# A change to a kernel

A Trainium2 kernel in Tile. Each change is traced through the code before it is run; then its result is given, and at the end why.

## The inputs

From the reference program:

~~~python
D_MODEL = 1024
BATCH = 1
SEQ = 128
DEPTH = 2
DEC_BATCH = 1
DEC_SEQ = 128
PAST_LEN = 128
GRID_W = 64
N_BRANCH = 4
BRANCH_W = D_MODEL // N_BRANCH
CHUNK = 64
Q_BLOCK = 128
D_FF = 2816
N_MOD = 9
RMS_EPS = 1e-6
A_N = 64
A_HEADS = BRANCH_W // A_N
A_W = A_HEADS * A_N
A_LORA_W = 64
A_LORA_A = 64
A_LORA_G = 160
A_GN_EPS = 64e-5
A_SIZES = (A_W, A_W, A_W, A_LORA_W, A_LORA_W, A_LORA_A, A_LORA_A, A_LORA_G)
A_COLS = 3 * A_W + 2 * A_LORA_W + 2 * A_LORA_A + A_LORA_G
B_HEADS = 4
B_DK = BRANCH_W // (2 * B_HEADS)
B_DV = BRANCH_W // B_HEADS
B_LORA = 16
GLA_TAU = 16.0
B_QK = B_HEADS * B_DK
B_V = B_HEADS * B_DV
B_SIZES = (B_QK, B_QK, B_V, B_LORA, B_LORA, B_V)
B_COLS = 2 * B_QK + 2 * B_V + 2 * B_LORA
C_HEADS = 4
C_DK = BRANCH_W // C_HEADS
C_DV = BRANCH_W // C_HEADS
CONV_W = 3
C_QKV = C_HEADS * (2 * C_DK + C_DV)
C_V = C_HEADS * C_DV
C_SIZES = (C_QKV, C_V, C_HEADS, C_HEADS, C_HEADS, C_HEADS)
C_COLS = C_QKV + C_V + 4 * C_HEADS
D_HD = 64
~~~

## The kernel

This version passes the check below. Parts that the changes do not touch are left out, as marked.

~~~python
# ... lines 1 to 4 stand in the diff
import concourse.bass as bass
from concourse import mybir
F32 = mybir.dt.float32
F32R = mybir.dt.float32r
BF16 = mybir.dt.bfloat16
I32 = mybir.dt.int32
AF = mybir.ActivationFunctionType
ALU = mybir.AluOpType
AX = mybir.AxisListType
PSUM = bass.MemoryType.PSUM
DRAM = bass.MemoryType.DRAM
DEPTH = 2
D = 1024
DFF = 2816
NFF = DFF // 128
# ... lines 20 to 26 stand in the diff
    s = np.arange(128)[:, None]
    t = np.arange(128)[None, :]
    f = lambda m: np.asarray(m, np.float32)
    parts = {}
    parts["ident"] = f(s == t)
    parts["lt_le"] = np.concatenate([f(s < t), f(s <= t)], 1)
# ... lines 33 to 61 left out
    ch = np.arange(128) % 64
# ... lines 63 to 65 left out
    inv = (1.0 / (np.float32(10000.0) ** (np.arange(0, 32, 2, dtype=np.float32) / np.float32(32)))).astype(np.float32)
# ... lines 67 to 69 left out
    for k, v in parts.items():
        off[k] = (o, v.shape[1])
        o += v.shape[1]
    return (np.ascontiguousarray(np.concatenate(list(parts.values()), 1)), off, np.concatenate(rope, 1),
# ... lines 74 to 84 stand in the diff
        nc = self.nc
        E = ctx.enter_context
        self.cp = E(tc.tile_pool(name="cp", bufs=1))
        self.raw = E(tc.tile_pool(name="raw", bufs=RAW_BUFS))
        self.hl = E(tc.tile_pool(name="hl", bufs=HI_BUFS))
        self.hp = E(tc.tile_pool(name="hp", bufs=1))
        self.ad = E(tc.tile_pool(name="ad", bufs=1))
        self.sm = E(tc.tile_pool(name="sm", bufs=2))
        self.ps = E(tc.tile_pool(name="ps", bufs=2, space=PSUM))
        self.pw = E(tc.tile_pool(name="pw", bufs=2, space=PSUM))
        self.py = E(tc.tile_pool(name="py", bufs=2, space=PSUM))
        self.mr = None
        self.ch = 0
        self.dr = E(tc.tile_pool(name="dr", bufs=2, space=DRAM))
# ... lines 99 to 101 left out
        self.wg = self.cp.tile([128, CONSTB.shape[1]], BF16, name="wg")
        self.ident = self.C["ident"]
        self.ones = self.cp.tile([128, 128], F32, name="ones")
        nc.gpsimd.memset(self.ones, 1.0)
        self.zb = self.cp.tile([1, 128], BF16, name="zb")
# ... lines 107 to 112 stand in the diff
            nc.gpsimd.memset(pad[:, :, :, 129:130], 0.0)
    def col(self, v):
# ... lines 115 to 119 left out
    def mmt(self, name="mm"):
        return self.ps.tile([128, 512], F32, tag="mm", name=name)
    def wkt(self, name="wk"):
        return self.pw.tile([128, 512], F32, tag="wg" if self.ch else "wk", name=name)
    def act(self, out, in_, func, bias=0.0, scale=1.0, accum=None):
        kw = {} if accum is None else {"accum_out": accum}
        if isinstance(bias, float) and bias != 0.0:
            p0 = out.base_partition() if hasattr(out, "base_partition") else 0
            bias = self.col(bias)[p0:p0 + out.shape[0]]
        self.nc.scalar.activation(out, in_, func, bias=bias, scale=scale, **kw)
    def tt(self, out, a, b, op):
        self.nc.vector.tensor_tensor(out, a, b, op)
    def stt(self, out, a, s, b, op0, op1):
        self.nc.vector.scalar_tensor_tensor(out, a, s, b, op0, op1)
    def ts(self, out, a, s1, s2, op0, op1=ALU.bypass):
        if s2 is None:
            self.nc.vector.tensor_scalar(out, a, s1, None, op0)
        else:
            self.nc.vector.tensor_scalar(out, a, s1, s2, op0, op1)
    def mm(self, out, lhsT, rhs, start, stop):
        self.nc.tensor.matmul(out, lhsT, rhs, start=start, stop=stop)
    def tr(self, out, in_):
        p0 = in_.base_partition()
        n = in_.shape[0]
        self.nc.tensor.transpose(out, in_, self.ident[p0:p0 + n, p0:p0 + n])
# ... lines 145 to 158 stand in the diff
            w = n * nc_
            self.tc.cur_priority -= SPLIT
            self.split(hi[:, :w], lo[:, :w], raw[:, k0 * nc_:k0 * nc_ + w])
            self.tc.cur_priority += SPLIT
            return [p[:, :w].rearrange("p (k c) -> p k c", k=n) for p in (hi, lo)]
        return part
    def gemm(self, out2, wview, nkc, xhi, xlo, ncol=256, segs=None):
        nm = (ncol + 127) // 128
        step, sub = 1024 // ncol, 512 // ncol
        for k0 in range(0, nkc, step):
            nk = min(step, nkc - k0)
            if segs is None:
                srcs = [(0, wview[:, k0:k0 + nk, :])]
            else:
                srcs = [(o, wview[:, k0:k0 + nk, c0:c0 + n]) for o, c0, n in segs]
            part = self.wload(srcs, nk, ncol)
            for kk in range(0, nk, sub):
                n2 = min(sub, nk - kk)
                wh, wl = part(kk, n2)
                for m in range(nm):
                    o = out2[:, m * 256:(m + 1) * 256]
                    sl = slice(m * 128, (m + 1) * 128)
                    for k in range(n2):
                        kc = k0 + kk + k
                        self.mm(o, wh[:, k, sl], xhi[:, kc, :], start=(kc == 0 and m == 0), stop=False)
                        self.mm(o, wh[:, k, sl], xlo[:, kc, :], start=False, stop=False)
                        self.mm(o, wl[:, k, sl], xhi[:, kc, :], start=False,
                                stop=(kc == nkc - 1 and m == nm - 1))
    def params_g(self):
        self.G = self.cp.tile([128, 24 + 72 * DEPTH], F32, name="prm_g")
        self.nc.sync.dma_start(out=self.G, in_=self.ia["pk_g"])
        self.nc.sync.dma_start(out=self.ident, in_=self.ia["consts"][:, 0:128])
        self.bm = [self.G[:, 24 + 72 * l:96 + 72 * l] for l in range(DEPTH)]
# ... lines 192 to 194 left out
    def params(self):
        self.P = []
        for l in range(DEPTH):
            P = self.cp.tile([128, PRM], F32, name=f"prm{l}")
# ... lines 199 to 206 left out
    def load_x(self):
        self.xT = self.cp.tile([128, 8, 256], F32, name="xT")
        for h in range(2):
            self.nc.scalar.dma_start(out=self.xT[:, 4 * h:4 * h + 4], in_=self.ia["pk_x"][:, 4 * h:4 * h + 4])
    def cond(self):
        nc = self.nc
        self.cT = self.cp.tile([128, 8, 32], F32, name="cT")
        nc.gpsimd.memset(self.cT, 0.0)
        c = self.G[:, 0:16].rearrange("p (s k) -> p k s", s=2)
        th = self.cp.tile([128, 8, 2], F32, name="cth")
        self.act(th, c, AF.Tanh, scale=0.5)
# ... lines 218 to 262 stand in the diff
        gs = self.sm.tile([128, 8, 2], F32, tag="gs", name="gs")
        g = P[:, 46 + 8 * i:54 + 8 * i].unsqueeze(2).to_broadcast([128, 8, 2])
        self.stt(gs, m[:, 24 * i + 8:24 * i + 16, :], 1.0, g, ALU.add, ALU.mult)
        return gs, m[:, 24 * i:24 * i + 8, :]
    def gatecols(self, l, i):
        ga = self.sm.tile([128, 8, 2], F32, tag="ga", name="ga")
# ... lines 269 to 279 stand in the diff
            self.stt(y, t, 1.5, y, ALU.subtract, ALU.mult)
        return y
    def rstd(self):
        p = self.wkt("pss")
        acc = self.t("shf", [128, 2, 256], name="ssq")
# ... lines 285 to 302 left out
    def headnorm(self, x, n, scale, eps):
# ... lines 304 to 313 left out
        for o in range(0, n, 512):
            p = self.wkt("phr")
            for g in range(min(512, n - o) // 128):
                for e in range(2):
                    j = 2 * (o // 128 + g) + e
                    self.mm(p[64 * e:64 * e + 64, 128 * g:128 * g + 128], y[:, j:j + 1].to_broadcast([128, 64]),
                            self.ident, True, True)
            res.append(p)
        return res
    def adaln(self, l, i):
# ... lines 324 to 332 stand in the diff
            for k in range(8):
                self.tt(u[:, k], u[:, k], r, ALU.mult)
                for s in range(2):
                    c = slice(128 * s, 128 * s + 128)
                    self.act(hhi[:, k, c], u[:, k, c], AF.Identity, bias=sh[:, k, s:s + 1])
# ... lines 338 to 352 stand in the diff
            zhi = zp.tile([128, NFF, 256], F32R, name="zhi")
            zlo = zp.tile([128, NFF, 256], F32R, name="zlo")
            for j in range(NFF // 2):
                pg, pu = self.mmt("pg"), self.mmt("pu")
                self.gemm(pg, wi[:, :, 256 * j:256 * j + 256], 8, hhi, hlo)
                self.gemm(pu, wi[:, :, DFF + 256 * j:DFF + 256 * j + 256], 8, hhi, hlo)
                z = zp.tile([128, 512], F32, tag="z", name="z", bufs=2)
                self.act(z, pg, AF.Tanh, scale=0.5)
                self.stt(z, z, 1.0, pg, ALU.add, ALU.mult)
                self.tt(z, z, pu, ALU.mult)
                zv = z.rearrange("p (m t) -> p m t", m=2)
# ... lines 364 to 377 stand in the diff
                x = self.xT[:, k + m, s * 128:(s + 1) * 128]
                self.stt(x, p[:, m * 256 + s * 128:m * 256 + s * 128 + 128], ga[:, k + m, s:s + 1], x,
                         ALU.mult, ALU.add)
    def t(self, tag, shape, dtype=F32, name=None, bufs=None):
        pool = self.ad if tag in ("hsq", "shf", "pad") else self.mx
        return pool.tile(shape, dtype, tag=tag, name=name or tag, bufs=bufs)
    def mixing(self, l):
        hhi, hlo = self.adaln(l, 1)
# ... lines 386 to 409 stand in the diff
        self.act(pad[:, :, :, 1:129], p.rearrange("p (m s t) -> p m s t", m=2, s=2), AF.Copy)
        return pad
    def proj_a(self, l):
        P, d = self.P[l]
        w, (hhi, hlo) = self.win, self.h
# ... lines 415 to 428 left out
    def proj_c(self, l):
        P, _ = self.P[l]
        w, (hhi, hlo) = self.win, self.h
        self.QC = QC = self.t("QC", [128, 6, 2, 128])
# ... lines 433 to 448 left out
        w, (hhi, hlo) = self.win, self.h
# ... lines 450 to 452 left out
        self.act(sr, p, AF.Tanh, scale=0.5)
        self.stt(sr, sr, 1.0, p, ALU.add, ALU.mult)
        return sr
    def proj_t(self, l):
        nc = self.nc
        w, (hhi, hlo) = self.win, self.h
        self.VB = self.t("VB", [128, 2, 256])
        self.VD = self.t("VD", [128, 2, 128])
        self.SC = self.t("SC", [128, 2, 16])
        pt = [self.mmt("pT"), self.mmt("pT")]
        for k0 in range(0, 8, 2):
            part = self.wload([(0, w[:, k0:k0 + 2, B0 + 256:B0 + 512]), (256, w[:, k0:k0 + 2, D0 + 384:D0 + 512]),
                               (384, w[:, k0:k0 + 2, C0 + 1024:C0 + 1040])], 2, 400)
            for k in range(2):
                kc = k0 + k
                wh, wl = part(k, 1)
                for s in range(2):
                    o = pt[s][:, :400]
                    xh, xl = hhi[:, kc, s * 128:(s + 1) * 128], hlo[:, kc, s * 128:(s + 1) * 128]
                    self.mm(o, xh, wh[:, 0], start=(kc == 0), stop=False)
                    self.mm(o, xl, wh[:, 0], start=False, stop=False)
# ... lines 474 to 481 stand in the diff
        p = self.mmt("pB")
        self.gemm(p, w[:, :, B0:B0 + 256], 8, hhi, hlo)
        pv = p.rearrange("p (m s t) -> p m s t", m=2, s=2)
        self.act(self.QB[:, 0], pv[:, 0], AF.Copy, scale=32 ** -0.5)
        self.act(self.QB[:, 1], pv[:, 1], AF.Copy)
        self.SRB = self.proj_gate(B0 + 544, "SRB")
    def proj_d(self, l):
        w, (hhi, hlo) = self.win, self.h
        self.QD = self.t("QD", [128, 3, 2, 128])
        p = self.mmt("pD")
        self.gemm(p, w, 8, hhi, hlo, segs=[(64 * (2 * (h % 2) + h // 2), D0 + 64 * h, 64) for h in range(4)])
# ... lines 493 to 496 left out
    def rwkv_front(self, l):
# ... lines 498 to 504 left out
        gs = self.t("e4", [128, 4, 256], name="gs")
# ... lines 506 to 514 left out
        th = self.t("w1c", [128, 2, 128], name="thw")
# ... lines 516 to 523 left out
        self.act(sg, sg, AF.Tanh, scale=0.5)
        self.ts(sg, sg, 1.0, None, ALU.add)
        ta = self.t("b4", [128, 2, 512], name="ta")
        for d in range(2):
            p = self.wkt()
            for c in range(2):
                self.mm(p[:, 256 * c:256 * c + 256], aup[64 * d:64 * d + 64, 128 * c:128 * c + 128],
                        flat(PA[64 * d:64 * d + 64, 7]), True, True)
                self.act(ta[:, d, 256 * c:256 * c + 256], p[:, 256 * c:256 * c + 256], AF.Tanh, scale=0.5,
                         bias=dv[:, 20 + 2 * d + c:21 + 2 * d + c])
        KR = self.t("c4", [128, 2, 2, 256], name="KR")
# ... lines 535 to 537 left out
        for c in range(2):
            self.ts(krv[:, c], k[:, c], P[:, 14 + c:15 + c], None, ALU.mult)
            self.ts(kka[:, c], k[:, c], dv[:, 24 + c:25 + c], None, ALU.mult)
        rs, = self.headnorm(kr, 512, 1.0, 1e-6)
# ... lines 542 to 555 stand in the diff
        self.ts(sgd[0:32, 1], sgd[0:32, 1], 0.5, 0.5, ALU.mult, ALU.add)
# ... lines 557 to 561 left out
        self.gA = self.t("gA", [128, 512])
        self.act(self.gA, p, AF.Copy)
        self.SA = SA = self.t("S", [128, 4, 2, 4, 128], name="SA")
# ... lines 565 to 569 left out
        for d in range(2):
# ... lines 571 to 606 left out
                def prod(j, e):
                    p = self.wkt()
                    rows = slice(64 * e, 64 * e + 64)
                    for c in range(2):
                        self.mm(p[:, 256 * c:256 * c + 256], BK[rows, s, c, j], AR[rows, s, c], True, True)
                    return p.rearrange("p (c a t) -> p a c t", c=2, a=2)
# ... lines 613 to 638 left out
            fb = self.t("fb", [128, 2, 2, 128], bufs=2)
            for c in range(2):
                self.ts(BK[:, 0, c], BK[:, 0, c], el[:, c, 0:1], None, ALU.mult)
            p = self.wkt()
# ... lines 643 to 649 stand in the diff
            self.stt(bon[:, c], kds[:, c], P[:, 18 + c:19 + c], r[:, c], ALU.mult, ALU.mult)
        p = self.wkt()
        self.mm(p, C["bo"], bon.rearrange("p c s t -> p (c s t)"), True, True)
        self.tt(bon, p.rearrange("p (c s t) -> p c s t", c=2, s=2), v, ALU.mult)
    def yhead(self, y, s, h):
        c, e = h // 2, h % 2
        return y[64 * e:64 * e + 64, 256 * s + 128 * c:256 * s + 128 * c + 128]
# ... lines 657 to 663 stand in the diff
            for s in range(2):
                src = S[rows, 2 * d + s, 0, :, 32 * b:32 * b + 32]
# ... lines 666 to 683 stand in the diff
            tmp = self.t("itmp", [128, 144])
            tv = tmp[:, :n * m].rearrange("p (c t) -> p c t", c=n)
            a = L[:, j, j + 1:32].unsqueeze(1).to_broadcast([128, n, m])
# ... lines 687 to 701 stand in the diff
            p = self.wkt("sv")
            for s, h, c in sys:
                self.mm(p[rows, c], self.T[d][rows, 4 * s + h], U[rows, 2 * d + s, h], True, True)
            self.act(flat(rows, d), p[rows], AF.Copy)
        for n in range(4):
            i = n
            rows = slice(32 * i, 32 * i + 32)
# ... lines 709 to 715 left out
            rows = slice(32 * i, 32 * i + 32)
# ... lines 717 to 724 left out
        sf = self.t("sfin", [128, 256], bufs=1)
        self.act(sf, p[:, 0:256], AF.Copy)
        self.nc.sync.dma_start(out=dst, in_=sf)
    def rwkv_back(self, l):
        C = self.C
        P, dv = self.P[l]
        UA, SA = self.UA, self.SA
# ... lines 732 to 767 left out
    def delta_front(self, l):
        nc, ia, C = self.nc, self.ia, self.C
        P, dv = self.P[l]
        QC = self.QC
        S0 = self.t("S0", [128, 2, 2, 128], name="S0C")
        nc.sync.dma_start(out=S0, in_=ia["pk_c"][l].rearrange("p (d c v) -> p d c v", d=2, c=2))
        ab = P[:, 70:86]
# ... lines 775 to 777 left out
        VC = big[:, 2048:2560].rearrange("p (s c) -> p s c", s=2)
        for j in range(2):
            rs, = self.headnorm(QC[:, 2 * j:2 * j + 2].rearrange("p c s t -> p (c s t)"), 512, 1.0, 1e-6)
            rv = rs.rearrange("p (c s t) -> p c s t", c=2, s=2)
            for s in range(2):
                self.stt(KQ[:, s, :, 1 - j], QC[:, 2 * j:2 * j + 2, s], 1.0 if j else 0.125, rv[:, :, s], ALU.mult, ALU.mult)
        p = self.wkt()
        for s in range(2):
# ... lines 786 to 797 stand in the diff
        ea = self.t("ea", [128, 8])
        self.act(ea, ab[:, 0:8], AF.Exp)
        gx = self.t("gx", [128, 2, 8])
        gl = self.t("gl", [128, 2, 8])
        self.tt(gx, self.SC[:, :, 8:16], ab[:, 8:16].unsqueeze(1).to_broadcast([128, 2, 8]), ALU.add)
        self.act(gl, gx, AF.Abs)
        self.act(gl, gl, AF.Exp, scale=-1.0)
        self.act(gl, gl, AF.Ln, bias=1.0)
# ... lines 806 to 828 left out
        self.SD = SD = self.t("S", [128, 4, 2, 4, 128], name="SD")
        self.UD = UD = self.t("U", [128, 4, 4, 64], name="UD")
        hv = lambda p: p.rearrange("p (h t) -> p h t", h=4)
        for s in range(2):
# ... lines 833 to 846 left out
            for e in range(2):
                rows = slice(64 * e, 64 * e + 64)
# ... lines 849 to 852 left out
                pv = pg.rearrange("p (c j t) -> p j c t", c=2, j=2)
                for d in range(2):
                    for j in range(2):
                        self.tt(eh(SD[:, 2 * d + s, j], e), pv[:, j], eh(DM[d], e), ALU.mult)
            if s == 1:
                for d in range(2):
                    self.gather(SD, d)
# ... lines 860 to 866 stand in the diff
                        self.mm(p[:, 128 * c:128 * c + 128], EK[:, d, c, 0], S0[:, d, c], True, True)
                        self.mm(self.yC[:, 256 + 128 * c:384 + 128 * c], S0[:, d, c], EK[:, d, c, 1], False, False)
                    self.tt(U, VC[:, s], p[:, 0:256], ALU.subtract)
    def delta_back(self, l):
        P, dv = self.P[l]
        UD, SD = self.UD, self.SD
# ... lines 873 to 894 left out
        rv = rs.rearrange("p (s c t) -> p c s t", s=2, c=2)
# ... lines 896 to 902 left out
        up = self.t("upB", [128, 256])
        ab = self.t("kd", [128, 256], name="abB")
        self.S0B = S0 = self.t("S0B", [128, 2, 2, 128])
# ... lines 906 to 917 left out
        self.act(lb, lb, AF.Exp, scale=-1.0)
        self.act(lb, lb, AF.Ln, bias=1.0)
# ... lines 920 to 928 left out
    def gla(self, l):
# ... lines 930 to 936 left out
        for s in range(2):
# ... lines 938 to 951 left out
            for d in range(2):
# ... lines 953 to 966 left out
                for i, lv in enumerate(LVLS):
# ... lines 968 to 976 left out
                    if lv == 64:
                        p = self.wkt()
                        s0, t0 = 64 * su, 64 * tu
                        self.mm(p[s0:s0 + 64, 0:256], Z[:, o, s0:s0 + 64], zq, True, True)
                        self.act(AT[s0:s0 + 64, :, t0:t0 + 64], p[s0:s0 + 64, 0:256].rearrange("p (h t) -> p h t", h=4),
                                 AF.Copy)
                    elif lv == 32:
                        p = self.wkt()
# ... lines 985 to 991 stand in the diff
                        for b in range(4):
                            cs = slice(32 * b, 32 * b + 32)
                            self.mm(pc[cs, 64 * g:64 * g + 64], Z[:, o + i, cs], zq[:, :, 16 * b:16 * b + 16], True, True)
                        X = self.t("X", [128, 4, 16])
                        m0 = 32 + 16 * (5 * d + g)
# ... lines 997 to 1006 left out
            for d in range(2):
# ... lines 1008 to 1010 left out
                else:
# ... lines 1012 to 1022 stand in the diff
    def attention(self, l):
        nc, ia, C = self.nc, self.ia, self.C
        P, dv = self.P[l]
        QD = self.QD
# ... lines 1027 to 1032 left out
        KK = self.t("upB", [128, 256], name="KK")
# ... lines 1034 to 1045 left out
        yD = self.t("S0T", [128, 2, 2, 128], name="yoD")
        for s in range(2):
# ... lines 1048 to 1066 left out
            PT = []
            for kb in range(nk):
# ... lines 1069 to 1071 left out
                pt = self.t("cd"[kb] + "4", [128, 4, 128], name="PT")
                self.act(pt, p.rearrange("p (h t) -> p h t", h=4), AF.Copy)
                PT.append(pt)
            vs = [self.VD[:, 0]] if s == 0 else [cv, self.VD[:, 1]]
            p = self.wkt()
            for h in range(4):
                e, c, n = h % 2, h // 2, h // 2
# ... lines 1079 to 1085 stand in the diff
    def gate(self, m, j, th):
        w, (hhi, hlo) = self.win, self.h
        p = self.mmt("pg")
# ... lines 1089 to 1118 stand in the diff
        for j in range(4):
            self.split(ghi[:, 2 * j:2 * j + 2], glo[:, 2 * j:2 * j + 2], self.merged[:, 2 * j:2 * j + 2])
        ga = self.gatecols(l, 1)
        wo = self.ia["w_out"][l].rearrange("(k p) c -> p k c", p=128)
        for k, n in OUT_UNITS:
            p = self.mmt("po")
            self.gemm(p, wo[:, :, 128 * k:128 * (k + n)], 8, ghi, glo, ncol=128 * n)
            self.residual(p, k, n, ga)
    def finish(self):
# ... lines 1128 to 1149 stand in the diff
WEIGHTS = ["w_mod", "ffn_w_in", "ffn_w_out", "w_in", "w_branch", "w_out"]
OUTS = [("o_y", (128, 8, 256)), ("o_k", (DEPTH, 128, 128)), ("o_v", (DEPTH, 128, 128)),
        ("o_rwkv", (DEPTH, 2, 128, 256)), ("o_gla", (DEPTH, 2, 128, 256)), ("o_delta", (DEPTH, 2, 128, 256))]
def pack(i):
    f = lambda a: np.asarray(a)
    rows = lambda a: f(a).reshape(-1, 128)
    L = range(DEPTH)
# ... lines 1157 to 1161 left out
    P, A, B, C, D_ = [], [], [], [], []
# ... lines 1163 to 1175 left out
        S = np.zeros((128, 2, 2, 128), np.float32)
# ... lines 1177 to 1182 left out
        up = np.zeros((128, 256), np.float32)
        up[32:48, :128], up[48:64, 128:] = g("gla_alpha_up")
        st = f(i["state_gla"])[0, l]
        S = np.zeros((128, 2, 2, 128), np.float32)
# ... lines 1187 to 1192 left out
        S = np.zeros((128, 2, 2, 128), np.float32)
# ... lines 1194 to 1221 left out
    oa = {n: nc.dram_tensor("out_" + n, s, F32, kind="ExternalOutput").ap() for n, s in OUTS}
    with _tile.TileContext(nc, pool_alloc_mode="queue") as tc:
# ... lines 1224 to 1226 left out
~~~

## The check

Each version is built for the chip and then run in the instruction-level simulator with its race detector on. The run must end, and the outputs must be finite and agree with the reference within bounds. A version can fail by a data race, a semaphore race, a deadlock, NaN or inf, wrong values, a read of memory that it has not written, or a refusal by the build. The simulator fills memory that was never written with NaN and refuses most reads of bytes that still belong to an earlier tile. Tile gives a tile its slot at its first write; tiles of one tag take their slots in the order in which the code first writes them, while other ready work may be reordered; a deadlock over slots is found when the kernel is built.

## Change 1, to the kernel above

~~~diff
--- before.py
+++ after.py
@@ -1,4 +1,5 @@
 from contextlib import ExitStack
+from functools import partial
 import math
 import ml_dtypes
 import numpy as np
@@ -20,7 +21,6 @@
 OUT_UNITS = ((0, 2), (2, 2), (4, 2), (6, 1), (7, 1))
 LVLS = (64, 32, 16, 8, 4, 2, 1)
 RAW_BUFS, HI_BUFS = 3, 4
-PRIO = 0
 RW_C = 0.5 * math.exp(-0.5)
 A0, B0, C0, D0, G0 = 0, 1184, 1984, 3024, 3536
 def constants():
@@ -74,11 +74,15 @@
             np.concatenate(wg + [f(s == t)] + [-30000.0 * f(m) for m in (s > t, s < t)], 1).astype(ml_dtypes.bfloat16))
 CONSTS, COFF, ROPE, CONSTB = constants()
 NEG = CONSTB.shape[1] - 256
-ORDER = """proj_a rwkv_front gla_pre proj_t invA proj_d proj_b attention proj_c rwkv_back delta_front invC gla delta_back
-    m3 m0 m1 gates2 m2"""
-HIGH = 100000
+ORDER = """proj_a rwkv_front gla_pre proj_t invA proj_d proj_b attention proj_c rwkv_back delta_front invC gla
+    b30 b31 b32 b33 b00 b01 b02 b03 delta_back b10 b11 b12 b13 g20 g21 u20 g22 u21 g23 u22 u23"""
 SPLIT = 60
-KEEP = (6, 6, 6, 0)
+POOLQ = 0
+CP = "vvvvvvvvvppp"
+TAILA, TAILC = 22, 22
+PARTS = (((0, 1), (0, 2), (0, 3)), ((1, 0), (1, 1)), ((1, 2), (1, 3)), ())
+KEEP = (17, 17, 17, 0)
+MRAW, NQ = 16, 15
 class Net:
     def __init__(self, ctx, tc, ia, oa, dbg=None):
         self.tc, self.nc, self.ia, self.oa, self.dbg = tc, tc.nc, ia, oa, dbg or {}
@@ -107,6 +111,7 @@
         nc.gpsimd.memset(self.zb, 0.0)
         self.cols = {}
         self.npad = 0
+        self.nraw = self.tail = 0
         self.pads = [self.ad.tile([128, 2, 2, 130], F32, name=f"pad{i}") for i in range(2)]
         for pad in self.pads:
             nc.gpsimd.memset(pad[:, :, :, 0:1], 0.0)
@@ -145,14 +150,26 @@
     def split(self, hi, lo, src):
         self.act(hi, src, AF.Copy)
         self.tt(lo, src, hi.bitcast(F32), ALU.subtract)
+    def after(self, later, earlier):
+        self.tc.add_manual_dep(later.ins, earlier.ins.name,
+                               mybir.DependencyInfo(mybir.DependencyClass.NoSync, mybir.DependencyReason.DATA),
+                               reason="issue order")
+    def copy(self, eng, out, in_):
+        if eng == "a":
+            self.act(out, in_, AF.Copy)
+        else:
+            (self.nc.vector if eng == "v" else self.nc.gpsimd).tensor_copy(out, in_)
     def dump(self, name, ap):
         if name in self.dbg:
             self.nc.sync.dma_start(out=self.dbg[name], in_=ap)
     def wload(self, srcs, nk, nc_):
         raw = self.raw.tile([128, 1024], F32, tag="raw", name="raw")
         rv = raw[:, :nk * nc_].rearrange("p (k c) -> p k c", k=nk)
+        self.nraw += 1
+        if self.tail and self.nraw >= self.tail:
+            self.inverse_out()
         for o, v in srcs:
-            self.nc.sync.dma_start(out=rv[:, :, o:o + v.shape[2]], in_=v)
+            self.last_raw = self.nc.sync.dma_start(out=rv[:, :, o:o + v.shape[2]], in_=v)
         def part(k0, n):
             hi = self.hl.tile([128, 512], F32R, tag="hi", name="hi")
             lo = self.hl.tile([128, 512], F32R, tag="lo", name="lo")
@@ -218,45 +235,62 @@
         self.ts(th, th, 0.5, 0.5, ALU.mult, ALU.add)
         self.tt(self.cT[:, :, 0:2], th, c, ALU.mult)
         self.mod = [self.cp.tile([128, 72, 2], F32, name=f"mod{l}") for l in range(DEPTH)]
-    def mod_part(self, pool, l, q):
+    def mod_part(self, tiles, l, q):
         nc = self.nc
         w = self.ia["w_mod"][l].rearrange("(k p) c -> p k c", p=128)
         na = 2 if q < 4 else 1
-        acc = self.py.tile([128, 512], F32, tag="y", name="acc")
-        for k in range(8):
+        raws, acc = {}, []
+        def load(k, a):
+            raws[k, a] = tiles()
+            c0 = q * 2048 + a * 1024
+            for t in raws[k, a]:
+                n = t.shape[1]
+                nc.sync.dma_start(out=t, in_=w[:, k, c0:c0 + n])
+                c0 += n
+        def prod(k, a):
+            if not acc:
+                acc.append(self.py.tile([128, 512], F32, tag="y", name="acc"))
+            raw = raws.pop((k, a))
+            n = 1024 // len(raw) // 256
+            for j in range(4):
+                self.mm(acc[0][32 * j:32 * j + 32, 256 * a:256 * a + 256], self.cT[:, k, :],
+                        raw[j // n][:, 256 * (j % n):256 * (j % n) + 256], k == 0 and a == 0, k == 7 and a == na - 1)
+        def last():
+            row = self.sm.tile([128, 512], F32, tag="mrow", name="modrow", bufs=1)
+            self.act(row[:, :256 * na], acc[0][:, :256 * na], AF.Copy)
+            p = self.py.tile([128, 512], F32, tag="y", name="acct")
+            for c in range(2 * na):
+                self.tr(p[:, c * 128:(c + 1) * 128], row[:, c * 128:(c + 1) * 128])
             for a in range(na):
-                raw = pool.tile([128, 1024], F32, tag="mraw", name="mraw", bufs=6)
-                c0 = q * 2048 + a * 1024
-                nc.sync.dma_start(out=raw[:, :1024], in_=w[:, k, c0:c0 + 1024])
-                for j in range(4):
-                    self.mm(acc[32 * j:32 * j + 32, 256 * a:256 * a + 256], self.cT[:, k, :],
-                            raw[:, 256 * j:256 * j + 256], k == 0 and a == 0, k == 7 and a == na - 1)
-                yield
-        row = pool.tile([128, 512], F32, tag="mrow", name="modrow", bufs=2)
-        nc.vector.tensor_copy(row[:, :256 * na], acc[:, :256 * na])
-        p = self.py.tile([128, 512], F32, tag="y", name="acct")
-        for c in range(2 * na):
-            self.tr(p[:, c * 128:(c + 1) * 128], row[:, c * 128:(c + 1) * 128])
-        for a in range(na):
-            v = p[:, 256 * a:256 * a + 256].rearrange("p (c j e) -> p j c e", c=2, j=4)[:, :, :, 0:2]
-            k0 = 16 * q + 8 * a
-            b = self.bm[l][:, k0:k0 + 8].rearrange("p (j c) -> p j c", j=4).unsqueeze(3)
-            o = self.mod[l][:, k0:k0 + 8, :].rearrange("p (j c) e -> p j c e", j=4)
-            for e in range(2):
-                self.tt(o[:, :, :, e:e + 1], v[:, :, :, e:e + 1], b, ALU.add)
+                v = p[:, 256 * a:256 * a + 256].rearrange("p (c j e) -> p j c e", c=2, j=4)[:, :, :, 0:2]
+                k0 = 16 * q + 8 * a
+                b = self.bm[l][:, k0:k0 + 8].rearrange("p (j c) -> p j c", j=4).unsqueeze(3)
+                o = self.mod[l][:, k0:k0 + 8, :].rearrange("p (j c) e -> p j c e", j=4)
+                for e in range(2):
+                    self.tt(o[:, :, :, e:e + 1], v[:, :, :, e:e + 1], b, ALU.add)
+        ka = [(k, a) for k in range(8) for a in range(na)]
+        return [partial(load, *x) for x in ka], [partial(prod, *x) for x in ka] + [last]
+    def queue(self, parts):
+        self.mr = ExitStack()
+        self.loads, self.prods, self.done = [], [], [0, 0]
+        if not parts:
+            return
+        pool = self.mr.enter_context(self.tc.tile_pool(name="mr", bufs=1))
+        tiles = lambda: [pool.tile([128, 1024], F32, tag="mraw", name="mraw", bufs=MRAW)]
+        for p in parts:
+            x, y = self.mod_part(tiles, *p)
+            self.loads += x + [lambda: None]
+            self.prods += y
+    def fill(self, nload, nprod):
+        for i, (n, steps) in enumerate(((max(nload, nprod), self.loads), (nprod, self.prods))):
+            while self.done[i] < min(n, len(steps)):
+                steps[self.done[i]]()
+                self.done[i] += 1
     def flush(self):
         if self.mr is not None:
-            for _ in self.filler:
-                pass
+            self.fill(len(self.loads), len(self.prods))
             self.mr.close()
             self.mr = None
-    def fill(self, n):
-        tc = self.tc
-        tc.cur_priority += PRIO
-        for _ in range(n):
-            if next(self.filler, 0) is not None:
-                break
-        tc.cur_priority -= PRIO
     def modcols(self, l, i):
         P, _ = self.P[l]
         m = self.mod[l]
@@ -269,11 +303,10 @@
         self.ts(ga, self.mod[l][:, 24 * i + 16:24 * i + 24, :], 0.5 if i == 1 else 0.25, None, ALU.mult)
         return ga
     def rsqrt(self, p, n, scale, eps):
-        w = self.sm.tile([128, 4, 16], F32, tag=f"nr{self.ch}", name="nr")
-        x, h, y, t = [w[:, i, :n] for i in range(4)]
-        self.ts(x, p, scale, eps, ALU.mult, ALU.add)
-        self.ts(y.bitcast(I32), x.bitcast(I32), -0.5, float(0x5F3759DF - 2 ** 31), ALU.mult, ALU.add)
+        w = self.sm.tile([128, 3, 16], F32, tag=f"nr{self.ch}", name="nr")
+        h, y, t = [w[:, i, :n] for i in range(3)]
         self.ts(h, p, 0.5 * scale, 0.5 * eps, ALU.mult, ALU.add)
+        self.ts(y.bitcast(I32), h.bitcast(I32), -0.5, float(0x5F3759DF - 2 ** 22 - 2 ** 31), ALU.mult, ALU.add)
         for _ in range(3):
             self.tt(t, y, y, ALU.mult)
             self.tt(t, t, h, ALU.mult)
@@ -324,9 +357,22 @@
         gs, sh = self.modcols(l, i)
         hhi = self.hp.tile([128, 8, 256], F32R, tag="hhi", name="hhi")
         hlo = self.hp.tile([128, 8, 256], F32R, tag="hlo", name="hlo")
-        with self.tc.tile_pool(name="up", bufs=1) as up:
-            u = up.tile([128, 8, 256], F32, name="u")
+        with ExitStack() as up:
+            if i == 2:
+                u = self.t("mg", [128, 8, 256], name="u")
+            else:
+                u = up.enter_context(self.tc.tile_pool(name="up", bufs=1)).tile([128, 8, 256], F32, name="u")
             r = self.rstd()
+            if l == 0 and i == 0:
+                for k in range(8):
+                    self.tt(u[:, k], self.xT[:, k], r, ALU.mult)
+                for k in range(8):
+                    for s in range(2):
+                        c = slice(128 * s, 128 * s + 128)
+                        self.act(hhi[:, k, c], u[:, k, c], AF.Identity, scale=gs[:, k, s:s + 1], bias=sh[:, k, s:s + 1])
+                        self.ts(u[:, k, c], u[:, k, c], gs[:, k, s:s + 1], sh[:, k, s:s + 1], ALU.mult, ALU.add)
+                    self.tt(hlo[:, k], u[:, k], hhi[:, k].bitcast(F32), ALU.subtract)
+                return hhi, hlo
             for k in range(8):
                 self.act(u[:, k, 0:128], self.xT[:, k, 0:128], AF.Identity, scale=gs[:, k, 0:1])
                 self.ts(u[:, k, 128:], self.xT[:, k, 128:], gs[:, k, 1:2], None, ALU.mult)
@@ -338,15 +384,12 @@
                     self.stt(hlo[:, k, c], u[:, k, c], sh[:, k, s:s + 1], hhi[:, k, c].bitcast(F32),
                              ALU.add, ALU.subtract)
         return hhi, hlo
-    def ffn(self, l, w, i, parts, keep=0):
+    def ffn(self, l, w, i):
         hhi, hlo = self.adaln(l, i)
         self.flush()
-        nfill = sum(17 if q < 4 else 9 for _, q in parts) - keep
-        NQ = 13 if nfill > 9 else 9
-        quota = [nfill * (n + 1) // NQ - nfill * n // NQ for n in range(NQ)] + [0] * (16 - NQ)
-        self.mr = ExitStack()
-        pool = self.mr.enter_context(self.tc.tile_pool(name="mr", bufs=1))
-        self.filler = (x for p in parts for x in self.mod_part(pool, *p))
+        f = 2 * l + w
+        self.queue(PARTS[f])
+        nl, keep = len(self.loads), KEEP[f]
         wi = self.ia["ffn_w_in"][l, w].rearrange("(k p) c -> p k c", p=128)
         wo = self.ia["ffn_w_out"][l, w].rearrange("(k p) c -> p k c", p=128)
         with self.tc.tile_pool(name="zp", bufs=1) as zp:
@@ -364,14 +407,14 @@
                 self.split(zhi[:, 2 * j:2 * j + 2, :], zlo[:, 2 * j:2 * j + 2, :], zv)
                 if l == 0 and w == 0 and j == 1:
                     self.consts()
-                self.fill(quota[j])
+                self.fill(nl * (j + 1) // NQ, (nl - keep) * (j + 1) // NQ)
             for j, (k, n) in enumerate(OUT_UNITS):
                 p = self.mmt("po")
                 self.gemm(p, wo[:, :, 128 * k:128 * (k + n)], NFF, zhi, zlo, ncol=128 * n)
                 if j == 0:
                     ga = self.gatecols(l, i)
                 self.residual(p, k, n, ga)
-                self.fill(quota[11 + j])
+                self.fill(nl * (j + 12) // NQ, (nl - keep) * (j + 12) // NQ)
     def residual(self, p, k, n, ga):
         for m in range(n):
             for s in range(2):
@@ -386,24 +429,25 @@
         self.flush()
         self.h = (hhi, hlo)
         self.win = self.ia["w_in"][l].rearrange("(k p) c -> p k c", p=128)
-        with self.tc.tile_pool(name="mx", bufs=1) as mx:
-            self.mx = mx
-            self.merge_start(l)
-            self.first = True
-            for step in ORDER.split():
-                high = step[0] == "*"
-                step = step.lstrip("*")
-                self.tc.cur_priority -= HIGH * high
-                self.ch = 1 if step in ("gla_pre", "gla", "attention") else 0
-                if step[0] == "m" and step[1].isdigit():
-                    self.branch(l, int(step[1]))
-                elif step[:3] == "inv":
-                    self.inverse(self.SA if step[3] == "A" else self.SD)
-                else:
-                    getattr(self, step)(l)
-                self.ch = 0
-                self.tc.cur_priority += HIGH * high
-            self.merge_out(l)
+        self.mr = ExitStack()
+        self.mx = self.mr.enter_context(self.tc.tile_pool(name="mx", bufs=1))
+        self.merge_start(l)
+        self.first = set(range(4))
+        self.g2 = []
+        for step in ORDER.split():
+            step, _, ahead = step.partition(":")
+            ahead = int(ahead or 0)
+            self.tc.cur_priority -= ahead
+            self.ch = 1 if step in ("gla_pre", "gla", "attention") else 0
+            if step[-1].isdigit():
+                self.branch(l, int(step[1]), int(step[2]), step[0])
+            elif step[:3] == "inv":
+                self.inverse(*((self.SA, TAILA) if step[3] == "A" else (self.SD, TAILC)))
+            else:
+                getattr(self, step)(l)
+            self.ch = 0
+            self.tc.cur_priority += ahead
+        self.merge_out(l)
     def padded(self, p):
         self.npad = 1 - self.npad
         pad = self.pads[self.npad]
@@ -474,8 +518,8 @@
                     self.mm(o, xh, wl[:, 0], start=False, stop=(kc == 7))
         for s in range(2):
             self.act(self.VB[:, s], pt[s][:, 0:256], AF.Copy)
-            nc.vector.tensor_copy(self.VD[:, s], pt[s][:, 256:384])
-            nc.vector.tensor_copy(self.SC[:, s], pt[s][:, 384:400])
+            self.copy(CP[8], self.VD[:, s], pt[s][:, 256:384])
+            self.copy(CP[8], self.SC[:, s], pt[s][:, 384:400])
     def proj_b(self, l):
         w, (hhi, hlo) = self.win, self.h
         self.QB = self.t("QB", [128, 2, 2, 128])
@@ -542,14 +586,14 @@
         rsv = rs.rearrange("p (c s t) -> p c s t", c=2, s=2)
         for s in range(2):
             self.tt(KR[:, s, :, 0:128], krv[:, :, s], rsv[:, :, s], ALU.mult)
-            nc.gpsimd.tensor_copy(KR[:, s, :, 128:256], r[:, :, s])
+            self.copy(CP[9], KR[:, s, :, 128:256], r[:, :, s])
         self.VA = VA = self.t("VA", [128, 2, 256])
         p = self.wkt()
         for s in range(2):
             for c in range(2):
                 o = s * 256 + c * 128
                 self.tr(p[:, o:o + 128], v[:, c, s])
-        nc.vector.tensor_copy(VA, p.rearrange("p (s c) -> p s c", s=2))
+        self.copy(CP[0], VA, p.rearrange("p (s c) -> p s c", s=2))
         self.act(sgd[:, 0], flat(PA[:, 8]), AF.Tanh, scale=0.5)
         self.act(sgd[0:32, 1], flat(PA[0:32, 9]), AF.Tanh, scale=0.5)
         self.ts(sgd[:, 0], sgd[:, 0], 0.5, 0.5, ALU.mult, ALU.add)
@@ -643,7 +687,7 @@
             for c in range(2):
                 for j in range(2):
                     self.tr(p[:, 256 * c + 128 * j:256 * c + 128 * j + 128], BK[:, 0, c, j])
-            nc.vector.tensor_copy(fb, p.rearrange("p (c j t) -> p c j t", c=2, j=2))
+            self.copy(CP[1], fb, p.rearrange("p (c j t) -> p c j t", c=2, j=2))
             self.fin.append(fb)
         self.bon = bon = kds
         for c in range(2):
@@ -657,7 +701,7 @@
     def gather(self, S, d):
         nc = self.nc
         if d == 0:
-            self.d1 = self.dr.tile([4, 16, 32, 32], F32, tag="d1", name="d1")
+            self.d1 = self.dr.tile([16, 4, 32, 32], F32, tag="d1", name="d1")
         G = self.t("GB", [128, 2, 4, 32], name="GB", bufs=2)
         for b in range(4):
             rows = slice(32 * b, 32 * b + 32)
@@ -666,18 +710,18 @@
                 if d == 1:
                     nc.vector.transpose(G[rows, s], src)
                 else:
-                    nc.gpsimd.tensor_copy(G[rows, s], src)
-            nc.sync.dma_start(out=self.d1[b, 8 * d:8 * d + 8].rearrange("y s t -> s y t"),
-                              in_=G[rows].rearrange("p s h t -> p (s h) t"))
-    def inverse(self, S):
+                    self.copy(CP[10], G[rows, s], src)
+        nc.sync.dma_start(out=self.d1[8 * d:8 * d + 8].rearrange("y b s t -> (b s) y t"),
+                          in_=G.rearrange("p s h t -> p (s h) t"))
+    def inverse(self, S, after):
         nc = self.nc
-        d2 = self.dr.tile([2, 4, 16, 16, 32], F32, tag="d2", name="d2")
+        d2 = self.dr.tile([16, 4, 16, 2, 32], F32, tag="d2", name="d2")
         L = self.t("a4", [128, 32, 32], name="Lb")
         T = self.t("b4", [128, 16, 32], name="Tb")
         nc.gpsimd.memset(T, 0.0)
         for e in range(2):
             r = slice(64 * e, 64 * e + 64)
-            nc.sync.dma_start(out=L[r], in_=self.d1.rearrange("b y s t -> (b y) s t"))
+            nc.sync.dma_start(out=L[r], in_=self.d1.rearrange("y b s t -> (y b) s t"))
             nc.gpsimd.memset(T[r].rearrange("p a b -> p (a b)")[:, e:512:34], 1.0)
         for j in range(31):
             n, m = j // 2 + 1, 31 - j
@@ -687,15 +731,23 @@
             b = T[:, 0:n, j:j + 1].to_broadcast([128, n, m])
             nc.gpsimd.tensor_tensor(tv, a, b, ALU.mult)
             nc.gpsimd.tensor_tensor(T[:, 0:n, j + 1:32], T[:, 0:n, j + 1:32], tv, ALU.subtract)
-        nc.sync.dma_start(out=d2.rearrange("e b y c t -> (e b y) c t"), in_=T)
+        self.inv = d2, T
+        self.tail = self.nraw + after
+    def inverse_out(self):
+        nc = self.nc
+        self.tail = 0
+        d2, T = self.inv
+        dma = nc.gpsimd.dma_start if POOLQ else nc.sync.dma_start
+        for e in range(2):
+            i = dma(out=d2[:, :, :, e].rearrange("y b c t -> (y b) c t"), in_=T[64 * e:64 * e + 64])
+            self.after(i, self.last_raw)
         TA = self.t("TA", [128, 16, 32])
-        for b in range(4):
-            for e in range(2):
-                nc.sync.dma_start(out=TA[32 * b + e:32 * b + 32:2], in_=d2[e, b].rearrange("y c t -> c y t"))
+        dma(out=TA, in_=d2.rearrange("y b c e t -> (b c e) y t"))
         TB = self.t("GB", [128, 8, 32], name="TB", bufs=2)
         nc.vector.transpose(TB, TA[:, 8:16])
         self.T = (TA[:, 0:8], TB)
     def solve(self, S, U):
+        self.tail_out()
         flat = lambda r, d: U[r, 2 * d:2 * d + 2].rearrange("p s h v -> p (s h v)")
         sys = [(s, h, slice(256 * s + 64 * h, 256 * s + 64 * h + 64)) for s in range(2) for h in range(4)]
         def own(d, rows):
@@ -786,12 +838,12 @@
             for c in range(2):
                 o = s * 256 + c * 128
                 self.tr(p[:, o:o + 128], QC[:, 4 + c, s])
-        nc.vector.tensor_copy(VC, p.rearrange("p (s c) -> p s c", s=2))
+        self.copy(CP[2], VC, p.rearrange("p (s c) -> p s c", s=2))
         self.KT = self.t("S0s", [128, 256], name="KT")
         p = self.wkt()
         for c in range(2):
             self.tr(p[:, 128 * c:128 * c + 128], KQ[:, 0, c, 0])
-        nc.vector.tensor_copy(self.KT, p[:, 0:256])
+        self.copy(CP[3], self.KT, p[:, 0:256])
         be = self.t("be", [128, 2, 8])
         self.act(be, self.SC[:, :, 0:8], AF.Tanh, scale=0.5)
         self.ts(be, be, 0.5, 0.5, ALU.mult, ALU.add)
@@ -860,7 +912,7 @@
             for d in range(2):
                 U = UD[:, 2 * d + s].rearrange("p h v -> p (h v)")
                 if s == 0:
-                    nc.gpsimd.tensor_copy(U, VC[:, s])
+                    self.copy(CP[11], U, VC[:, s])
                 else:
                     p = self.wkt()
                     for c in range(2):
@@ -985,7 +1037,7 @@
                         for b in range(2):
                             s0, t0 = 64 * b + 32 * su, 64 * b + 32 * tu
                             self.mm(p[s0:s0 + 32, 0:128], Z[:, o + 1, s0:s0 + 32], zq[:, :, 32 * b:32 * b + 32], True, True)
-                            nc.vector.tensor_copy(AT[s0:s0 + 32, :, t0:t0 + 32],
+                            self.copy(CP[6], AT[s0:s0 + 32, :, t0:t0 + 32],
                                                   p[s0:s0 + 32, 0:128].rearrange("p (h t) -> p h t", h=4))
                     else:
                         g = i - 2
@@ -1012,11 +1064,11 @@
                     p = self.wkt()
                     self.tr(p[:, 0:128], Zs[d][:, 0])
                     kt = self.t("ktB", [128, 128])
-                    nc.vector.tensor_copy(kt, p[:, 0:128])
+                    self.copy(CP[7], kt, p[:, 0:128])
                     p = self.wkt()
                     self.mm(p[:, 0:256], kt, self.VB[:, 0], True, True)
                     sf = self.t("upB", [128, 256], name="sfB")
-                    nc.vector.tensor_copy(sf, p[:, 0:256])
+                    self.copy(CP[4], sf, p[:, 0:256])
                     nc.sync.dma_start(out=self.oa["o_gla"][l, d], in_=sf)
         self.mm(yB, self.zb, self.wg[0:1, 0:512], False, True)
         self.headout(yB, 1, dv[:, 26:27], self.SRB)
@@ -1079,7 +1131,7 @@
                 for kb in range(nk):
                     self.mm(p[64 * e:64 * e + 64, 128 * c:128 * c + 128], vs[kb][:, 64 * n:64 * n + 64], PT[kb][:, h],
                             kb == 0, kb == nk - 1)
-            nc.vector.tensor_copy(yD[:, :, s], p[:, 0:256].rearrange("p (c t) -> p c t", c=2))
+            self.copy(CP[5], yD[:, :, s], p[:, 0:256].rearrange("p (c t) -> p c t", c=2))
         self.ymix(3, yD)
     def merge_start(self, l):
         self.merged = self.t("mg", [128, 8, 256])
@@ -1089,30 +1141,42 @@
         c0 = G0 + 1024 * m + 256 * j
         self.gemm(p, w[:, :, c0:c0 + 256], 8, hhi, hlo)
         self.act(th, p.rearrange("p (m t) -> p m t", m=2), AF.Tanh, scale=0.5)
-    def gates2(self, l):
-        g = [self.t(tag, [128, 4, 256], name="g2") for tag in ("a4", "b4")]
-        self.g2 = [g[j // 2][:, 2 * (j % 2):2 * (j % 2) + 2] for j in range(4)]
-        for j in range(4):
-            self.gate(2, j, self.g2[j])
-    def branch(self, l, m):
-        first, self.first = self.first, False
+    def tail_out(self):
+        if self.tail:
+            self.inverse_out()
+    def branch(self, l, m, j, part):
+        if part == "g":
+            self.tail_out()
+            if j % 2 == 0:
+                self.g2 += [self.t("ab"[j // 2] + "4", [128, 4, 256], name="g2")]
+            self.gate(m, j, self.g2[j // 2][:, 2 * (j % 2):2 * (j % 2) + 2])
+            return
+        if part == "u":
+            if j == 0:
+                self.queue_mixing(l)
+            th = self.g2[j // 2][:, 2 * (j % 2):2 * (j % 2) + 2]
+        else:
+            th = self.t("th", [128, 2, 256], bufs=2)
+            self.gate(m, j, th)
         yhi, ylo = self.Y[m]
         wb = self.ia["w_branch"][l, m].rearrange("(k p) c -> p k c", p=128)
-        for j in range(4):
-            if m == 2:
-                th = self.g2[j]
-            else:
-                th = self.t("th", [128, 2, 256], bufs=2)
-                self.gate(m, j, th)
-            p = self.mmt("pu")
-            self.gemm(p, wb[:, :, 256 * j:256 * j + 256], 2, yhi, ylo)
-            pv = p.rearrange("p (m t) -> p m t", m=2)
-            mg = self.merged[:, 2 * j:2 * j + 2]
-            if first:
-                self.stt(mg, th, 1.0, pv, ALU.add, ALU.mult)
-            else:
-                self.stt(th, th, 1.0, pv, ALU.add, ALU.mult)
-                self.tt(mg, mg, th, ALU.add)
+        p = self.mmt("pu")
+        self.gemm(p, wb[:, :, 256 * j:256 * j + 256], 2, yhi, ylo)
+        pv = p.rearrange("p (m t) -> p m t", m=2)
+        mg = self.merged[:, 2 * j:2 * j + 2]
+        if j in self.first:
+            self.first.remove(j)
+            self.stt(mg, th, 1.0, pv, ALU.add, ALU.mult)
+        else:
+            self.stt(th, th, 1.0, pv, ALU.add, ALU.mult)
+            self.tt(mg, mg, th, ALU.add)
+    def queue_mixing(self, l):
+        tiles = [[self.t(tag, [128, 1024], name="mraw")] for tag in ("QC", "e4", "c4", "d4", "U")]
+        for pair in (("QB", "VB"), ("gA", "bon"), ("S0B", "SRB")):
+            tiles.append([self.t(tag, [128, 512], name="mraw") for tag in pair])
+        self.loads, self.prods = self.mod_part(iter(tiles).__next__, l, 4)
+        self.done = [0, 0]
+        self.fill(8, 0)
     def merge_out(self, l):
         ghi = self.t("big10", [128, 8, 256], F32R, name="ghi")
         glo = self.t("S", [128, 8, 256], F32R, name="glo")
@@ -1128,22 +1192,24 @@
         nc = self.nc
         r = self.rstd()
         for k in range(8):
-            self.stt(self.xT[:, k], self.xT[:, k], self.G[:, 16 + k:17 + k], r, ALU.mult, ALU.mult)
-            self.nc.sync.dma_start(out=self.oa["o_y"][:, k], in_=self.xT[:, k])
+            self.act(self.xT[:, k], self.xT[:, k], AF.Identity, scale=self.G[:, 16 + k:17 + k])
+        for k, n in ((0, 4), (4, 2), (6, 2)):
+            x = self.xT[:, k:k + n]
+            self.tt(x, x, r.unsqueeze(1).to_broadcast([128, n, 256]), ALU.mult)
+            self.nc.sync.dma_start(out=self.oa["o_y"][:, k:k + n], in_=x)
 def build(tc, ia, oa):
     with ExitStack() as ctx:
         net = Net(ctx, tc, ia, oa)
         net.params_g()
         net.load_x()
         net.cond()
-        with tc.tile_pool(name="m0", bufs=1) as pool:
-            for _ in net.mod_part(pool, 0, 0):
-                pass
+        net.queue([(0, 0)])
+        net.flush()
         net.params()
         for l in range(DEPTH):
-            net.ffn(l, 0, 0, [(l, 1), (l, 2), (l, 3)] if l == 0 else [(1, 2), (1, 3)], KEEP[2 * l])
+            net.ffn(l, 0, 0)
             net.mixing(l)
-            net.ffn(l, 1, 2, [(1, 0), (0, 4), (1, 1)] if l == 0 else [(1, 4)], KEEP[2 * l + 1])
+            net.ffn(l, 1, 2)
         net.flush()
         net.finish()
 PRM = 86
~~~

### Trace

1. Hunks in order.
 - Imports and constants: `partial` is added; `PRIO` and `HIGH` go; `ORDER` is rewritten; `POOLQ`, `CP`, `TAILA`, `TAILC`, `PARTS`, `MRAW`, `NQ` are new and `KEEP` changes.
 - `__init__`, `after`, `copy`, `wload`: `nraw`, `tail`, `last_raw`, and a call of `inverse_out` inside `wload`.
 - `mod_part`, `queue`, `fill`, `flush`: load and product lists; tag `mraw` gets 16 slots; `mrow` moves to pool `sm`.
 - `rsqrt`: three rows instead of four, with a new magic constant.
 - `adaln`: `u` uses tag `mg` for i == 2; a separate path serves l == 0, i == 0.
 - `ffn`: new quotas.
 - `mixing`: pool `mx` stays open until the next `flush`.
 - `gather`, `inverse`, `inverse_out`, `solve`: DRAM layouts of `d1` and `d2` change, and the output DMAs are deferred.
 - Many `tensor_copy` calls become `copy(CP[i])`.
 - `branch`, `queue_mixing`: single-j steps; q = 4 weights go into mixing tags.
 - `finish`, `build`: scaling split in two, three output DMAs, new queue calls.

2. `copy`. `CP = "vvvvvvvvvppp"` gives `v` for 0 to 8 and `p` for 9 to 11. Indices 9 (`KR`), 10 (`G`) and 11 (`U` from `VC`) were GpSimd copies and stay so, with SBUF on both sides. The PSUM sources use 0 to 8, all VectorE. The Trainium skill (PSUM) says GpSimd cannot touch PSUM; none does. Closed.

3. `rsqrt`. Does the new seed match? h = x/2, so bits(h) = bits(x) − 2^23 and −0.5·bits(h) = −0.5·bits(x) + 2^22. The constant subtracts 2^22, so the seed is the same. The −2^31 makes y negative, and three sign-flipping steps end positive, as before. `h` is written before it is read. Closed.

4. `gather`. `d1` is [16 y, 4 b, 32 s, 32 t], strides 4096, 1024, 32, 1. `"y b s t -> (b s) y t"` merges b and s (32·32 = 1024) into 128 rows of stride 32. `G` has partition 32b + s and free y = 4s' + h, so row 37 (b=1, s=5) lands at b=1, s=5. The load `"y b s t -> (y b) s t"` puts (y, b) on partition 64e + 4y + b. Both halves e receive the same blocks. Correct.

5. `inverse_out`. The ones at `e:512:34` sit at a·32 + 2a + e, so T's column a in half e means index 2a + e. The write goes to `d2[:, :, :, e]`, shape [16, 4, 16, 32], with y stride 4096 and b stride 1024, which merges to 64 rows. The read `"y b c e t -> (b c e) y t"` has b 1024, c 64, e 32: one run of 128 with stride 32. Partition = 32b + 2c + e, where the old `TA[32 * b + e:32 * b + 32:2]` put it. `TA[:, 0:8]` and the transpose of 8:16 are unchanged. Closed with equal values.

6. When does the deferred output run? After invA the visible loads are about: `proj_d` 2 or 3, `proj_b` 2 plus a gate, `proj_c` several. If the count misses 22, `solve` begins with `self.tail_out()`, so `self.T` is always set before use. After invC, b30 to b33 make 4·(2+1) = 12 loads and b00 to b02 make 9, in all 21. If `gla` loads no weights, the 22nd is b03's first and issues it, ahead of `delta_back`; otherwise it comes earlier, and `tail_out` covers the rest. `last_raw` exists by then, since every projection set it. `self.tail = 0` comes first, so it runs once.

7. Can the deferral close a cycle over slots? `T` in `b4` lives until the `d2` DMA, which has a NoSync edge to the latest raw load. That load needs a raw slot, freed by the splits, whose hi/lo slots are freed by PE work on gemms. Printed users of `b4` are `ta` (before) and `g2` at j = 2 (after `delta_back`). `GB` has two slots: A's two G tiles, then `TB`, then C's two, written in that order, C's after the A solve is traced. Users of `b4` in the left-out lines of `attention`, `gla` and `rwkv_back` cannot be seen. On the printed lines there is no cycle.

8. Modulation lists. For na = 2 each part has 16 loads plus a None and 16 products plus `last`, so indices agree; `fill` takes `max(nload, nprod)` loads first. In f = 0, nl = 51 and keep = 17. First trip: loads 3, products 2. Middle trip (j = 7): 27 and 18. At j + 12 = 15: loads 51 and products 34, so 16 raws are live afterwards. During that call loads run ahead: 48 loaded against 30 used, so loads 17 and 18 beyond wait for a slot. Is that a deadlock? They wait on products 31 and 32, whose raws are already loaded; nothing there needs the waiting loads. Last trip: 34·16//15 = 36 products, which starts the third part. Fine.

9. Is each mod column ready? Columns are 16q + 8a. `adaln(0,1)` reads 24:40, thus q = 1 and 2, finished by product 34. `(0,3)` is finished by mixing's `flush`, before `adaln(0,2)` reads 48:64. Gate 64:72 (q = 4) is read by `gatecols` after ffn's `flush`, which runs `queue_mixing`'s nine products. For layer 1: (1,0) is complete at 17, (1,1) flushed before the gate at 16:24, (1,2) complete before `adaln(1,1)`, (1,3) flushed, (1,4) by `queue_mixing(1)`. Every read has its writer.

10. PSUM accumulation in `acc`. `start` holds only at k = 0, a = 0. The Trainium skill (PSUM) says that clears the whole bank in the quadrants written; a = 1 then overwrites where bits are clear. Each j has its own quadrant, so no group clears another. `acc` is made lazily, so the q = 4 one does not hold a `y` slot beside `yB` and `yC`.

11. `queue_mixing`. q = 4 has na = 1: 8 loads, and 5 + 3 = 8 tile sets. With pairs, n = 1024//2//256 = 2 and `raw[j // 2][:, 256*(j%2)...]` stays in 512 columns. QC, e4, c4 and U hold at least 1024 floats, QB, VB, gA and S0B 512. Could an old tile still be needed? After u20 the steps use, of the mixing tags, only `a4`, `b4`, those of `Y`, `mg`, `big10` and `S`. The `mx` pool stays open until the products are traced in `flush`. Closed by `self.fill(len(self.loads), len(self.prods))` before `self.mr.close()`.

12. `branch`. Names ending in a digit parse as part, m, j. `g2` is reset per layer; j = 0 and j = 2 append, and g2j always precedes u2j. `first` hands each j's initial write of `mg` to b3j. Y[3], Y[0], Y[1] and Y[2] are each written before their steps.

13. `adaln`. Tag `mg` for `u` waits for `merged`'s readers in `merge_out`; shapes match. In the first path the ACTIVATE reads u before the in-place `ts`, an ordering Tile tracks. Two fp32 pointer scalars in one VectorE instruction share a dtype, as the Trainium skill (VectorE) asks. `hlo` takes u − `hhi`, so rounding differences are compensated. `finish` multiplies by G, then by r broadcast over n: the same product.

14. Space: `mraw` grows from 24 to 64 KiB while `zp` is about 48 KiB; `mx` is not open then. `mrow` adds 2 KiB permanently. The left-out pools prevent forming a total, so this is the remaining doubt.

15. Weighing: no printed line leads to a fault. The riskiest new access is the load of q = 4 weights into mixing tags with products after `adaln`; it closes with `flush` running the products before `mr.close()`. The second is the deferred `d2` read, closed by `tail_out` at the head of `solve`. Remaining risks are SBUF space and an unseen user of `b4`. The forecast is a pass.

Verdict before the run: it passes the check (chance of passing: 81 in 100).

### Result

The version passed the check.

## Why change 1 passed

A near version read memory that it had not written, or went out of bounds:

~~~text
RuntimeError: Attempt to read data for sbuf tensor mod1_109 (id: 17) accessed memory that's uninitialized
~~~

From that version to this one (the hunks that bear on the fault; 6 others are left out):

~~~diff
--- before.py
+++ after.py
@@ -75,12 +75,12 @@
 CONSTS, COFF, ROPE, CONSTB = constants()
 NEG = CONSTB.shape[1] - 256
-ORDER = """proj_a rwkv_front gla_pre proj_t invA proj_d proj_b attention proj_c rwkv_back delta_front invC gla m3 m0 delta_back
-    m1 gates2 m2"""
+ORDER = """proj_a rwkv_front gla_pre proj_t invA proj_d proj_b attention proj_c rwkv_back delta_front invC gla
+    b30 b31 b32 b33 b00 b01 b02 b03 delta_back b10 b11 b12 b13 g20 g21 u20 g22 u21 g23 u22 u23"""
 SPLIT = 60
 POOLQ = 0
 CP = "vvvvvvvvvppp"
 TAILA, TAILC = 22, 22
-PARTS = (((0, 1), (0, 2), (0, 3)), ((0, 4), (1, 0), (1, 1)), ((1, 2), (1, 3)), ((1, 4),))
-KEEP = (16, 16, 16, 0)
+PARTS = (((0, 1), (0, 2), (0, 3)), ((1, 0), (1, 1)), ((1, 2), (1, 3)), ())
+KEEP = (17, 17, 17, 0)
 MRAW, NQ = 16, 15
 class Net:
@@ -416,22 +430,23 @@
         self.h = (hhi, hlo)
         self.win = self.ia["w_in"][l].rearrange("(k p) c -> p k c", p=128)
-        with self.tc.tile_pool(name="mx", bufs=1) as mx:
-            self.mx = mx
-            self.merge_start(l)
-            self.first = True
-            for step in ORDER.split():
-                step, _, ahead = step.partition(":")
-                ahead = int(ahead or 0)
-                self.tc.cur_priority -= ahead
-                self.ch = 1 if step in ("gla_pre", "gla", "attention") else 0
-                if step[0] == "m" and step[1].isdigit():
-                    self.branch(l, int(step[1]))
-                elif step[:3] == "inv":
-                    self.inverse(*((self.SA, TAILA) if step[3] == "A" else (self.SD, TAILC)))
-                else:
-                    getattr(self, step)(l)
-                self.ch = 0
-                self.tc.cur_priority += ahead
-            self.merge_out(l)
+        self.mr = ExitStack()
+        self.mx = self.mr.enter_context(self.tc.tile_pool(name="mx", bufs=1))
+        self.merge_start(l)
+        self.first = set(range(4))
+        self.g2 = []
+        for step in ORDER.split():
+            step, _, ahead = step.partition(":")
+            ahead = int(ahead or 0)
+            self.tc.cur_priority -= ahead
+            self.ch = 1 if step in ("gla_pre", "gla", "attention") else 0
+            if step[-1].isdigit():
+                self.branch(l, int(step[1]), int(step[2]), step[0])
+            elif step[:3] == "inv":
+                self.inverse(*((self.SA, TAILA) if step[3] == "A" else (self.SD, TAILC)))
+            else:
+                getattr(self, step)(l)
+            self.ch = 0
+            self.tc.cur_priority += ahead
+        self.merge_out(l)
     def padded(self, p):
         self.npad = 1 - self.npad
@@ -1130,29 +1145,37 @@
         if self.tail:
             self.inverse_out()
-    def gates2(self, l):
-        self.tail_out()
-        g = [self.t(tag, [128, 4, 256], name="g2") for tag in ("a4", "b4")]
-        self.g2 = [g[j // 2][:, 2 * (j % 2):2 * (j % 2) + 2] for j in range(4)]
-        for j in range(4):
-            self.gate(2, j, self.g2[j])
-    def branch(self, l, m):
-        first, self.first = self.first, False
+    def branch(self, l, m, j, part):
+        if part == "g":
+            self.tail_out()
+            if j % 2 == 0:
+                self.g2 += [self.t("ab"[j // 2] + "4", [128, 4, 256], name="g2")]
+            self.gate(m, j, self.g2[j // 2][:, 2 * (j % 2):2 * (j % 2) + 2])
+            return
+        if part == "u":
+            if j == 0:
+                self.queue_mixing(l)
+            th = self.g2[j // 2][:, 2 * (j % 2):2 * (j % 2) + 2]
+        else:
+            th = self.t("th", [128, 2, 256], bufs=2)
+            self.gate(m, j, th)
         yhi, ylo = self.Y[m]
         wb = self.ia["w_branch"][l, m].rearrange("(k p) c -> p k c", p=128)
-        for j in range(4):
-            if m == 2:
-                th = self.g2[j]
-            else:
-                th = self.t("th", [128, 2, 256], bufs=2)
-                self.gate(m, j, th)
-            p = self.mmt("pu")
-            self.gemm(p, wb[:, :, 256 * j:256 * j + 256], 2, yhi, ylo)
-            pv = p.rearrange("p (m t) -> p m t", m=2)
-            mg = self.merged[:, 2 * j:2 * j + 2]
-            if first:
-                self.stt(mg, th, 1.0, pv, ALU.add, ALU.mult)
-            else:
-                self.stt(th, th, 1.0, pv, ALU.add, ALU.mult)
-                self.tt(mg, mg, th, ALU.add)
+        p = self.mmt("pu")
+        self.gemm(p, wb[:, :, 256 * j:256 * j + 256], 2, yhi, ylo)
+        pv = p.rearrange("p (m t) -> p m t", m=2)
+        mg = self.merged[:, 2 * j:2 * j + 2]
+        if j in self.first:
+            self.first.remove(j)
+            self.stt(mg, th, 1.0, pv, ALU.add, ALU.mult)
+        else:
+            self.stt(th, th, 1.0, pv, ALU.add, ALU.mult)
+            self.tt(mg, mg, th, ALU.add)
+    def queue_mixing(self, l):
+        tiles = [[self.t(tag, [128, 1024], name="mraw")] for tag in ("QC", "e4", "c4", "d4", "U")]
+        for pair in (("QB", "VB"), ("gA", "bon"), ("S0B", "SRB")):
+            tiles.append([self.t(tag, [128, 512], name="mraw") for tag in pair])
+        self.loads, self.prods = self.mod_part(iter(tiles).__next__, l, 4)
+        self.done = [0, 0]
+        self.fill(8, 0)
     def merge_out(self, l):
         ghi = self.t("big10", [128, 8, 256], F32R, name="ghi")
~~~

The easiest place to break is the last ninth of the modulation row. `gatecols(1, 2)` reads `mod1` columns 64:72, which only the q = 4 part writes, and it is traced at `if j == 0` of the output loop.

The near version queued `((1, 4),)` inside that same ffn. It had nl = 9 and keep = 0. After the eleventh input trip, `fill` had traced 9·11//15 = 6 of 9 products, so `last`, which writes `mod`, came after the read. The message names `mod1_109` as uninitialized; it does not name the reader, but this is the only read of `mod1` that the printed quotas place before its writer. Layer 0 escaped: its `(0, 4)` came first of 43 steps, and 27·11//15 = 19 products were traced by then.

The passing version makes `PARTS` empty there and issues the part in `queue_mixing`. Its nine steps are traced by `self.fill(len(self.loads), len(self.prods))` in the `flush` right after ffn's `adaln`, before any gate read. `self.mr` holds the `mx` pool open until then.

The deciding rule comes from the code and the message: Tile orders a read only behind writes traced before it.

On a chip. No chip run of this version is shown, and a pass in the simulator leaves that open.

The trace in hindsight. The forecast was right. Step 9 decided it: the q = 4 columns are read "after ffn's `flush`, which runs `queue_mixing`'s nine products", exactly where the near version failed. No step that the forecast rests on is false. The last reason in step 10 is: a tile takes its slot at its first write, so making `acc` lazily is not what keeps the q = 4 one from holding a `y` slot.

Step 9 left out layer 0's gate at 16:24, read with 34·11//15 = 24 products traced; `(0, 1)` ends at 17, so it holds.

Steps 6, 7 and 14 rested on left-out lines: the loads in `gla`, further users of `b4`, and the space total. The result settles those for build and simulator.

To carry over. When filler work is spread by quota over a phase that also reads its result, compute how many steps are traced at the first read, and check that the step writing the result is among them, for every layer.
